# A change to a kernel

A Trainium2 kernel in Tile. Each change is traced through the code before it is run; then its result is given, and at the end why.

## The inputs

From the reference program:

~~~python
D_MODEL = 1024
BATCH = 1
SEQ = 1024
DEPTH = 2
HEAD_DIM = 64
MIX_W = D_MODEL
MIX_HALF = MIX_W // 2
FOX_HEADS = MIX_HALF // HEAD_DIM
FOX_W = FOX_HEADS * HEAD_DIM
SSD_HD = HEAD_DIM
SSD_HEADS = MIX_HALF // SSD_HD
SSD_W = SSD_HEADS * SSD_HD
SSD_GROUPS = 2
SSD_STATE = 64
SSD_CONV = 4
SSD_CONV_DIM = SSD_W + 2 * SSD_GROUPS * SSD_STATE
SSD_CHUNK = 128
SB_HEADS = MIX_HALF // HEAD_DIM
SB_W = SB_HEADS * HEAD_DIM
GLA_HEADS = 4
GLA_DV = MIX_HALF // GLA_HEADS
GLA_DK = GLA_DV // 2
GLA_RANK = 16
GLA_CHUNK = 16
GLA_GATE_NORM = 16.0
D_FF = 4 * D_MODEL
Q_BLOCK = 128
EPS = 1e-5
N_EVEN = (DEPTH + 1) // 2
N_ODD = DEPTH // 2
AB_SPLITS = (FOX_W, FOX_W, FOX_W, FOX_HEADS, SSD_W, SSD_CONV_DIM, SSD_HEADS)
AB_IN = sum(AB_SPLITS)
CD_SPLITS = (SB_W, SB_W, SB_W, GLA_HEADS * GLA_DK, GLA_HEADS * GLA_DK,
             GLA_HEADS * GLA_DV, GLA_RANK, GLA_HEADS * GLA_DV)
CD_IN = sum(CD_SPLITS)
kernel_name = 'hybrid_fox_ssd_stickbreak_gla_trunk'
~~~

The reference program's inputs, by name, type and shape:

~~~text
x: float32 [1, 1024, 1024]
norm_mix: float32 [2, 1024]
norm_mlp: float32 [2, 1024]
norm_final: float32 [1024]
w_in_ab: float32 [1, 1024, 2832]
fox_f_bias: float32 [1, 8]
ssd_conv_w: float32 [1, 4, 768]
ssd_conv_b: float32 [1, 768]
ssd_dt_bias: float32 [1, 8]
ssd_a_log: float32 [1, 8]
ssd_d: float32 [1, 8]
ssd_norm: float32 [1, 512]
w_out_ab: float32 [1, 1024, 1024]
w_in_cd: float32 [1, 1024, 3088]
gla_gate_w2: float32 [1, 16, 256]
gla_gate_b: float32 [1, 256]
gla_norm: float32 [1, 128]
w_out_cd: float32 [1, 1024, 1024]
w_mlp_up: float32 [2, 1024, 4096]
w_mlp_down: float32 [2, 4096, 1024]
~~~

## The kernel

This version passes the check below.

~~~python
from contextlib import ExitStack
import concourse.bass as bass
import concourse.tile as tile
from concourse import mybir
from concourse.masks import make_identity
from concourse._compat import with_exitstack
F32 = mybir.dt.float32
F32R = mybir.dt.float32r
I32 = mybir.dt.int32
AF = mybir.ActivationFunctionType
ALU = mybir.AluOpType
PSUM = bass.MemoryType.PSUM
DRAM = bass.MemoryType.DRAM
P = 128
T = 1024
D = 1024
NTB = T // P
NKC = D // P
HF = 512
EPS = 1e-5
BIG = 1.0e30
WH = 528
NWH = 6
NRAW = 5
NORM_ACT = (4, 6)
NB = {"mm": 3, "sc": 2, "tr": 2, "av": 1}
class Net:
    def __init__(self, tc, ctx):
        self.tc, self.nc = tc, tc.nc
        self.n = 0
        self.turn = 0
        self.free = True
        open_ = lambda **k: ctx.enter_context(tc.tile_pool(**k))
        self.const = open_(name="const", bufs=1)
        self.act = open_(name="act", bufs=1)
        self.wp = open_(name="wp", bufs=1)
        self.dram = open_(name="dram", bufs=1, space=DRAM)
        self.ps = open_(name="ps", bufs=1, space=PSUM)
        self.ident = self.t(self.const, [P, P], "ident")
        make_identity(self.nc, self.ident)
        self.mhalf = self.t(self.const, [P, 8], "mhalf")
        self.nc.vector.memset(self.mhalf, -0.5)
        self.U = self.t(self.act, [P, 2, 2, NKC, HF], "U", F32R)
        self.uh = [self.U[:, 0, i] for i in range(2)]
        self.ul = [self.U[:, 1, i] for i in range(2)]
    def t(self, pool, shape, tag, dt=F32, bufs=None):
        self.n += 1
        k = {} if bufs is None else {"bufs": bufs}
        return pool.tile(list(shape), dt, tag=tag, name=f"{tag}_{self.n}", **k)
    def mm(self):
        self.turn += 1
        x = "msmsa"[self.turn % 5] if self.free else "m"
        if x == "s":
            return self.sc()
        if x == "a":
            return self.av()
        return self.t(self.ps, [P, HF], "mm", bufs=NB["mm"])
    def sc(self):
        return self.t(self.ps, [P, HF], "sc", bufs=NB["sc"])
    def tr(self):
        return self.t(self.ps, [P, HF], "tr", bufs=NB["tr"])
    def av(self):
        return self.t(self.ps, [P, HF], "av", bufs=NB["av"])
    def split(self, hi, lo, src):
        self.nc.scalar.copy(hi, src)
        self.nc.vector.tensor_tensor(out=lo, in0=src, in1=hi.bitcast(F32), op=ALU.subtract)
    def row(self, pool, src, tag="nrow", bufs=1):
        r = self.t(pool, [P, D], tag, bufs=bufs)
        self.nc.sync.dma_start(r, src.partition_broadcast(P))
        return r
    def raw(self, srcs, a, b):
        r = self.t(self.wp, [P, WH], "raw", bufs=NRAW)[:, :a * b]
        v = r.rearrange("p (a b) -> p a b", a=a)
        for c0, c1, s in srcs:
            self.nc.sync.dma_start(v[:, :, c0:c1], s)
        return r
    def wsplit(self, src, n, pool=None):
        if pool is None:
            hi = self.t(self.wp, [P, WH], "wh", F32R, bufs=NWH)[:, :n]
            lo = self.t(self.wp, [P, WH], "wl", F32R, bufs=NWH)[:, :n]
        elif pool == "raw":
            hi, lo = (self.t(self.wp, [P, WH], "raw", F32R, bufs=NRAW)[:, :n] for _ in range(2))
        else:
            hi = self.t(pool, [P, n], "wxh", F32R, bufs=2)
            lo = self.t(pool, [P, n], "wxl", F32R, bufs=2)
        self.split(hi, lo, src)
        return hi, lo
    def parts(self, srcs, a, b, per, pool=None):
        out = []
        for i in range(0, a, per):
            r = self.raw([(c0, c1, s[:, i:i + per]) for c0, c1, s in srcs], per, b)
            x = self.wsplit(r, per * b, pool if i >= a - 2 * per else None)
            x = [y.rearrange("p (a b) -> p a b", a=per) for y in x]
            out += [(x[0][:, k], x[1][:, k]) for k in range(per)]
        return out
    def rstd(self, pool, ssq, n, w):
        nc = self.nc
        ms = self.t(pool, [P, w], "ms", bufs=2)
        nc.vector.tensor_scalar(ms, ssq, 1.0 / n, EPS, ALU.mult, ALU.add)
        rs = self.t(pool, [P, w], "rs", bufs=2)
        nc.gpsimd.tensor_tensor(rs, ms, self.mhalf[:, :w], op=ALU.pow)
        return rs
    def normed(self, pool, src, w, out):
        nc = self.nc
        ssq = self.t(pool, [P, 1], "ssq", bufs=2)
        nc.scalar.activation(out, src, AF.Square, accum_out=ssq)
        rs = self.rstd(pool, ssq, D, 1)
        nc.vector.scalar_tensor_tensor(out, src, rs, w, ALU.mult, ALU.mult)
    def norm_T(self, pool, src, w, tb, xn=None):
        nc = self.nc
        xn = self.t(pool, [P, D], "xn", bufs=2) if xn is None else xn
        self.normed(pool, src, w, xn)
        hf, o = tb // 4, (tb % 4) * P
        for g in range(2):
            ps = self.tr()
            for k in range(4):
                kc = 4 * g + k
                nc.tensor.transpose(ps[:, k * P:(k + 1) * P], xn[:, kc * P:(kc + 1) * P], self.ident)
            v = ps.rearrange("p (k t) -> p k t", k=4)
            self.split(self.uh[hf][:, 4 * g:4 * g + 4, o:o + P],
                       self.ul[hf][:, 4 * g:4 * g + 4, o:o + P], v)
    def projA(self, w, c0, evict):
        v = w[:, c0:c0 + P].rearrange("(k p) c -> p k c", p=P)
        ws = self.parts([(0, P, v)], NKC, P, 4)
        nc = self.nc
        for hf in range(2):
            ps = self.mm()
            for kc in range(NKC):
                wh, wl = ws[kc]
                for i, (a, b) in enumerate(((wh, self.uh), (wh, self.ul), (wl, self.uh))):
                    nc.tensor.matmul(ps, a, b[hf][:, kc], start=kc == 0 and i == 0,
                                     stop=kc == NKC - 1 and i == 2)
            evict(hf, ps)
    def group(self, srcs, n):
        return self.parts(srcs, NKC, n, 2)
    def mulB(self, ws, tb, n):
        nc = self.nc
        hf, o = tb // 4, (tb % 4) * P
        ps = self.mm()[:, :n]
        for kc in range(NKC):
            wh, wl = ws[kc]
            uh, ul = self.uh[hf][:, kc, o:o + P], self.ul[hf][:, kc, o:o + P]
            for i, (a, b) in enumerate(((uh, wh), (uh, wl), (ul, wh))):
                nc.tensor.matmul(ps, a, b, start=kc == 0 and i == 0,
                                 stop=kc == NKC - 1 and i == 2)
        return ps
    def whole(self, w, c0, pool):
        v = w[:, c0:c0 + HF].rearrange("(k p) c -> p k c", p=P)
        return self.parts([(0, HF, v)], NKC, HF, 1, pool)
    def qk_pair(self, w, cq, ck):
        nc = self.nc
        qs = [self.t(self.qp, [P, T], f"qs{e}", F32R) for e in range(2)]
        kh = [self.t(self.qp, [P, T], f"kh{e}", F32R) for e in range(2)]
        kl = self.t(self.qp, [P, T], "kl", F32R)
        def put_q(hf, ps):
            hs = slice(hf * HF, (hf + 1) * HF)
            for e in range(2):
                own, oth = slice(64 * e, 64 * e + 64), slice(64 - 64 * e, 128 - 64 * e)
                nc.scalar.mul(qs[e][own, hs], ps[own], 0.125)
                nc.vector.scalar_tensor_tensor(qs[e][oth, hs], ps[own], 0.125,
                                               qs[e][own, hs].bitcast(F32), ALU.mult, ALU.subtract)
        def put_k(hf, ps):
            hs = slice(hf * HF, (hf + 1) * HF)
            for e in range(2):
                own, oth = slice(64 * e, 64 * e + 64), slice(64 - 64 * e, 128 - 64 * e)
                nc.scalar.copy(kh[e][own, hs], ps[own])
                nc.scalar.copy(kh[e][oth, hs], ps[own])
                nc.vector.tensor_tensor(out=kl[own, hs], in0=ps[own],
                                        in1=kh[e][own, hs].bitcast(F32), op=ALU.subtract)
        self.projA(w, cq, put_q)
        self.projA(w, ck, put_k)
        return qs, kh, kl
    def v_tiles(self):
        return [self.t(self.qp, [P, T], "v", F32R, bufs=8).rearrange("p (h d) -> p h d", d=P)
                for _ in range(NTB)]
    def put_v(self, v, tb, h0, n, ps):
        x = ps.rearrange("p (h d) -> p h d", d=64)
        y = v[tb][:, h0:h0 + n]
        self.split(y[:, :, 0:64], y[:, :, 64:128], x)
    def attend(self, pool, p, qkt, v, rows, catT):
        nc = self.nc
        qs, kh, kl = qkt
        for e in range(2):
            h, own = 2 * p + e, slice(64 * e, 64 * e + 64)
            for hf in range(2):
                av = self.av()
                nj = 4 * hf + 4
                probs = []
                for i in range(4 * hf, nj):
                    n = (i + 1) * P
                    ts = slice(i * P, (i + 1) * P)
                    chunks = []
                    for c in range(0, n, HF):
                        m = min(HF, n - c)
                        ps = self.sc()
                        nc.tensor.matmul(ps[:, :m], qs[e][:, ts], kh[e][:, c:c + m],
                                         start=True, stop=False)
                        nc.tensor.matmul(ps[:, :m], qs[e][own, ts], kl[own, c:c + m],
                                         start=False, stop=True)
                        chunks.append((c, m, ps))
                    probs.append(rows(h, i, n, chunks))
                lag = []
                def apply(j, o, halves):
                    for k, x in enumerate(halves):
                        nc.tensor.matmul(av[:, o:], v[j][:, h], x[:, o:],
                                         start=j == 0 and k == 0, stop=j == nj - 1 and k == 1)
                for j in range(nj):
                    o = max(j - 4 * hf, 0) * P
                    ps = self.tr()
                    for i in range(max(j, 4 * hf), nj):
                        k = i - 4 * hf
                        nc.tensor.transpose(ps[:, k * P:(k + 1) * P],
                                            probs[k][:, j * P:(j + 1) * P], self.ident)
                    ph = self.t(pool, [P, HF], "ph", F32R, bufs=3)
                    pl = self.t(pool, [P, HF], "pl", F32R, bufs=3)
                    self.split(ph[:, o:], pl[:, o:], ps[:, o:])
                    lag.append((j, o, (ph, pl)))
                    if len(lag) > 2:
                        apply(*lag.pop(0))
                for x in lag:
                    apply(*x)
                lo = self.t(pool, [64, HF], "ylo", bufs=1)
                nc.scalar.copy(lo, av[64:128])
                y = self.t(pool, [64, HF], "y", bufs=1)
                nc.vector.tensor_tensor(out=y, in0=av[0:64], in1=lo, op=ALU.add)
                nc.sync.dma_start(catT[p, own, hf * HF:(hf + 1) * HF], y)
    def prob_tile(self, pool, i, n):
        return self.t(pool, [P, n], f"pr{i}", bufs=1)
    def load_cat(self, pool, tag, catT, hf):
        for kc in range(4):
            raw = self.t(pool, [P, HF], tag, bufs=2)
            self.nc.sync.dma_start(raw, catT[kc, :, hf * HF:(hf + 1) * HF])
            self.split(self.uh[hf][:, kc], self.ul[hf][:, kc], raw)
    def residual(self, hpool, res):
        h = [self.t(hpool, [P, D], f"h{tb}") for tb in range(NTB)]
        for tb in range(NTB):
            self.nc.sync.dma_start(h[tb], res[tb * P:(tb + 1) * P, :])
        return h
    def out_proj(self, h, w, done):
        nc = self.nc
        self.free = True
        v = w.rearrange("(k p) c -> p k c", p=P)
        def add(ws, tb, g):
            ps = self.mulB(ws, tb, 256)
            s = h[tb][:, g * 256:(g + 1) * 256]
            nc.vector.tensor_tensor(out=s, in0=s, in1=ps, op=ALU.add)
        def group(g, pool=None):
            return self.parts([(0, 256, v[:, :, g * 256:(g + 1) * 256])], NKC, 256, 2, pool)
        for g in range(2):
            ws = group(g)
            for tb in range(NTB):
                add(ws, tb, g)
        ws = [group(2), group(3, "raw")]
        for t in range(4):
            for g in range(2):
                for tb in (t, t + 4):
                    add(ws[g], tb, 2 + g)
            late = done(t)
        return late
    def scratch(self, pool, w):
        x = self.t(pool, [P, 2, 3, 4, HF], "E", F32R).bitcast(F32)
        x = x.rearrange("p a b (c u) t -> p (a b c) (u t)", u=2)
        self.nc.sync.dma_start(x[:, 0], w.partition_broadcast(P))
        return [x[:, i] for i in range(12)]
    def norm_S(self, pool, h, w, E):
        nc = self.nc
        row = self.row(pool, w, "q4", 4)
        F = lambda: self.t(pool, [P, HF], "f", bufs=5)
        v4 = lambda x: x.rearrange("p (k t) -> p k t", k=4)
        def pair(t):
            cs = slice(t * P, (t + 1) * P)
            def put(src, hi, lo):
                self.split(hi, lo, v4(src))
            def banks(tb, get):
                xn = self.t(pool, [P, D], "q4", bufs=4)
                self.normed(pool, h[tb], row, xn)
                out = []
                for g in range(2):
                    ps = get()
                    for k in range(4):
                        kc = 4 * g + k
                        nc.tensor.transpose(ps[:, k * P:(k + 1) * P], xn[:, kc * P:(kc + 1) * P],
                                            self.ident)
                    out.append(ps)
                return out
            b11, b21 = banks(t, self.tr)
            put(b11, self.uh[0][:, 0:4, cs], self.ul[0][:, 0:4, cs])
            put(b21, self.uh[0][:, 4:8, cs], self.ul[0][:, 4:8, cs])
            b12, b22 = banks(t + 4, self.sc)
            c12 = F()
            nc.scalar.copy(c12, b12)
            t1, t2 = F(), F()
            t34 = self.t(pool, [P, 2, HF], "q4", bufs=4) if t == 3 else (F(), F())
            t3, t4 = (t34[:, 0], t34[:, 1]) if t == 3 else t34
            def first():
                nc.vector.tensor_tensor(out=t1, in0=c12, in1=b11, op=ALU.subtract)
                nc.vector.tensor_tensor(out=t2, in0=b22, in1=t1, op=ALU.subtract)
                nc.vector.tensor_tensor(out=t3, in0=b22, in1=c12, op=ALU.subtract)
                nc.vector.tensor_tensor(out=t4, in0=b21, in1=t2, op=ALU.subtract)
                put(t2, E[:, 0, 0, :, cs], E[:, 1, 0, :, cs])
            late = [
                first,
                lambda: put(t1, self.uh[1][:, 0:4, cs], self.ul[1][:, 0:4, cs]),
                lambda: put(t3, E[:, 0, 1, :, cs], E[:, 1, 1, :, cs]),
                lambda: put(t4, E[:, 0, 2, :, cs], E[:, 1, 2, :, cs]),
                lambda: put(b22, self.uh[1][:, 4:8, cs], self.ul[1][:, 4:8, cs])]
            if t == 3:
                return late
            for f in late:
                f()
        return pair
    def mlp(self, pool, h, wu, wd, E, scratch, done, late):
        nc = self.nc
        G = 2 * P
        NG = wu.shape[1] // G
        F = lambda: self.t(pool, [P, HF], "f", bufs=5)
        U = self.U
        B11, B21 = [U[:, i, 0, 0:4] for i in range(2)], [U[:, i, 0, 4:8] for i in range(2)]
        T1, B22 = [U[:, i, 1, 0:4] for i in range(2)], [U[:, i, 1, 4:8] for i in range(2)]
        T2, T3, T4 = ([E[:, i, j] for i in range(2)] for j in range(3))
        def prod(ps, A, B):
            ah, al = (x.rearrange("p (k c) -> p k c", c=P) for x in A)
            for kc in range(4):
                for i, (a, b) in enumerate(((ah, B[0]), (ah, B[1]), (al, B[0]))):
                    nc.tensor.matmul(ps, a[:, kc], b[:, kc], start=kc == 0 and i == 0,
                                     stop=kc == 3 and i == 2)
            return ps
        def put(c, hT, hf, m):
            nc.scalar.activation(c, c, AF.Relu)
            nc.scalar.activation(c, c, AF.Square)
            self.split(hT[hf][0][:, m], hT[hf][1][:, m], c)
        def op(out, a, b, f):
            nc.vector.tensor_tensor(out=out, in0=a, in1=b, op=f)
        def late_next():
            if late:
                late.pop(0)()
        def first(g):
            src = wu[:, g * G:(g + 1) * G].rearrange("(k p) c -> p k c", p=P)
            a11 = self.raw([(0, P, src[:, 0:4, 0:P])], 4, P)
            a12 = self.raw([(0, P, src[:, 4:8, 0:P])], 4, P)
            A11, A12 = self.wsplit(a11, HF), self.wsplit(a12, HF)
            get = self.sc if g else lambda: self.t(self.ps, [P, HF], "mm", bufs=NB["mm"])
            p1 = F()
            nc.scalar.copy(p1, prod(get(), A11, B11))
            late_next()
            c11 = F()
            op(c11, p1, prod(get(), A12, B21), ALU.add)
            return src, a11, a12, p1, c11
        def rest(g, src, a11, a12, p1, c11):
            a21 = self.raw([(0, P, src[:, 0:4, P:G])], 4, P)
            a22 = self.raw([(0, P, src[:, 4:8, P:G])], 4, P)
            hT = [[self.t(pool, [P, 2, HF], "q4", F32R, bufs=4) for _ in range(2)]
                  for _ in range(2)]
            s1, s2 = F(), F()
            op(s1, a21, a22, ALU.add)
            op(s2, s1, a11, ALU.subtract)
            S2 = self.wsplit(s2, HF)
            P6 = prod(self.tr(), S2, T2)
            S1 = self.wsplit(s1, HF)
            u2 = p1
            op(u2, p1, P6, ALU.add)
            late_next()
            P5 = prod(self.tr(), S1, T1)
            put(c11, hT, 0, 0)
            s3 = F()
            op(s3, a11, a21, ALU.subtract)
            S3 = self.wsplit(s3, HF)
            late_next()
            P7 = prod(self.sc(), S3, T3)
            u3 = F()
            op(u3, u2, P7, ALU.add)
            A22 = self.wsplit(a22, HF)
            late_next()
            P4 = prod(self.av(), A22, T4)
            op(u2, u2, P5, ALU.add)
            c22 = F()
            op(c22, u3, P5, ALU.add)
            put(c22, hT, 1, 1)
            s4 = s2
            op(s4, a12, s2, ALU.subtract)
            S4 = self.wsplit(s4, HF)
            late_next()
            P3 = prod(self.tr(), S4, B22)
            op(u3, u3, P4, ALU.add)
            put(u3, hT, 0, 1)
            op(u2, u2, P3, ALU.add)
            put(u2, hT, 1, 0)
            return hT
        def weights(g):
            ws = {}
            for nh in range(2):
                for m in range(2):
                    r = self.raw([(0, HF, wd[g * G + m * P:g * G + (m + 1) * P,
                                             nh * HF:(nh + 1) * HF].unsqueeze(1))], 1, HF)
                    ws[nh, m] = self.wsplit(r, HF)
            return ws
        def down(g, hT, ws):
            last = g == NG - 1
            if last:
                S = scratch()
            order = [(nh, tb) for nh in range(2) for tb in range(NTB)]
            if last:
                order = [(nh, tb) for tb in range(NTB) for nh in range(2)]
            for nh, tb in order:
                ps = self.t(self.ps, [P, HF], "mm", bufs=NB["mm"])
                hf, o = tb // 4, (tb % 4) * P
                for m in range(2):
                    a, b = (x[:, m, o:o + P] for x in hT[hf])
                    wh, wl = ws[nh, m]
                    nc.tensor.matmul(ps, a, wh, start=m == 0, stop=False)
                    nc.tensor.matmul(ps, a, wl, start=False, stop=False)
                    nc.tensor.matmul(ps, b, wh, start=False, stop=m == 1)
                s = h[tb][:, nh * HF:(nh + 1) * HF]
                nc.vector.tensor_tensor(out=s, in0=s, in1=ps, op=ALU.add)
                if last and nh == 1:
                    done(tb, S)
        cur = first(0)
        for g in range(NG):
            hT = rest(g, *cur)
            ws = weights(g)
            if g + 1 < NG:
                cur = first(g + 1)
            down(g, hT, ws)
def fox_values(net, pool, w, v, f_bias, dt_bias, x, row):
    nc, t = net.nc, net.t
    src = w.rearrange("(k p) c -> p k c", p=P)
    cols = [[(0, 256, src[:, :, 1024:1280]), (256, 264, src[:, :, 2824:2832])],
            [(0, 264, src[:, :, 1280:1544])]]
    br = t(pool, [P, 2, 8], "br")
    nc.sync.dma_start(br[:, 0], f_bias.partition_broadcast(P))
    nc.sync.dma_start(br[:, 1], dt_bias.partition_broadcast(P))
    y = t(pool, [P, 2, NTB, 8], "gy")
    for g in range(2):
        ws = net.group(cols[g], 264)
        for tb in range(NTB):
            if g == 0:
                net.norm_T(pool, x(tb), row, tb)
            ps = net.mulB(ws, tb, 264)
            net.put_v(v, tb, 4 * g, 4, ps[:, 0:256])
            nc.vector.tensor_tensor(out=y[:, 1 - g, tb], in0=ps[:, 256:264], in1=br[:, 1 - g],
                                    op=ALU.add)
    return y
def fox_gates(net, pool, y, a_log, gd, acd, dtT, acT):
    nc, t = net.nc, net.t
    nc.vector.tensor_scalar(y[:, 0], y[:, 0], -1.0, None, ALU.mult)
    e = t(pool, [P, 2, NTB, 8], "ge")
    nc.scalar.activation(e, y, AF.Abs)
    nc.scalar.activation(e, e, AF.Exp, scale=-1.0)
    d = t(pool, [P, 2, NTB, 8], "gdn")
    nc.vector.tensor_scalar(d, e, 2.0, None, ALU.add)
    nc.vector.reciprocal(d, d)
    nc.vector.tensor_tensor(out=e, in0=e, in1=d, op=ALU.mult)
    nc.vector.tensor_tensor(out=d, in0=e, in1=e, op=ALU.mult)
    r = t(pool, [P, 2, NTB, 8], "gr")
    nc.vector.tensor_scalar(r, d, 1.0 / 17.0, None, ALU.mult)
    for k in (15, 13, 11, 9, 7, 5, 3):
        nc.vector.scalar_tensor_tensor(r, r, 1.0 / k, d, ALU.add, ALU.mult)
    nc.vector.scalar_tensor_tensor(r, r, 1.0, e, ALU.add, ALU.mult)
    nc.vector.tensor_scalar(r, r, 2.0, None, ALU.mult)
    nc.vector.scalar_tensor_tensor(r, y, 0.0, r, ALU.max, ALU.add)
    sp = t(pool, [P, NTB, 64], "gsp")
    nc.vector.memset(sp, 0.0)
    nc.vector.tensor_copy(sp[:, :, 0:8], r[:, 0])
    nc.vector.tensor_copy(sp[:, :, 32:40], r[:, 1])
    nc.vector.tensor_copy(dtT, r[:, 1])
    fs = t(pool, [64, T], "fs")
    for hf in range(2):
        ps = net.tr()
        for k in range(4):
            nc.tensor.transpose(ps[:64, k * P:(k + 1) * P], sp[:, 4 * hf + k], net.ident)
        nc.scalar.copy(fs[:, hf * HF:(hf + 1) * HF], ps[:64])
    ac = t(pool, [64, 1], "acol")
    nc.sync.dma_start(ac[32:40], a_log.unsqueeze(1))
    nc.scalar.activation(ac[32:40], ac[32:40], AF.Exp)
    nc.vector.tensor_scalar(ac[32:40], ac[32:40], -1.0, None, ALU.mult)
    nc.vector.tensor_scalar(fs[32:40], fs[32:40], ac[32:40], None, ALU.mult)
    cs = t(pool, [64, T], "gcs")
    nc.vector.tensor_tensor_scan(cs[0:8], fs[0:8], fs[0:8], 0.0, ALU.add, ALU.bypass)
    for k in range(NTB):
        a, b = cs[32:40, k * P:(k + 1) * P], fs[32:40, k * P:(k + 1) * P]
        nc.vector.tensor_tensor_scan(a, b, b, 0.0, ALU.add, ALU.bypass)
    nc.sync.dma_start(gd, cs[0:8])
    nc.sync.dma_start(acd, cs[32:40])
    ps = net.tr().rearrange("p (b c) -> p b c", c=64)
    for tb in range(NTB):
        nc.tensor.transpose(ps[:, tb, 0:8], cs[32:40, tb * P:(tb + 1) * P],
                            net.ident[32:40, 32:40])
    nc.vector.tensor_copy(acT, ps[:, :, 0:8])
def fox(net, pool, w, gd, catT, v):
    nc, t = net.nc, net.t
    gb = {}
    def load(h):
        b = t(pool, [P, T], "gb", bufs=2)
        nc.sync.dma_start(b, gd[h].partition_broadcast(P))
        return b
    def rows(h, i, n, chunks):
        b = gb[h]
        last = None
        pr = net.prob_tile(pool, i, n)
        for c, k, ps in chunks:
            g = b[:, c:c + k]
            if c + k == n:
                m = t(pool, [P, HF], "gmask", bufs=2)[:, :k]
                nc.gpsimd.affine_select(m, g, [[-1, k]], ALU.is_ge, -BIG, base=i * P - c,
                                        channel_multiplier=1)
                g = m
            acc = t(pool, [P, 1], "nmax", bufs=8)
            nc.vector.tensor_tensor_reduce(pr[:, c:c + k], ps[:, :k], g, scale=-1.0,
                                           scalar=BIG if last is None else last,
                                           op0=ALU.add, op1=ALU.min, accum_out=acc)
            last = acc
        rs = t(pool, [P, 1], "rsum", bufs=8)
        nc.scalar.activation(pr, pr, AF.Exp, bias=last, scale=-1.0, accum_out=rs)
        ri = t(pool, [P, 1], "rinv", bufs=8)
        nc.vector.reciprocal(ri, rs)
        if i in NORM_ACT:
            nc.scalar.mul(pr, pr, ri)
        else:
            nc.vector.tensor_scalar(pr, pr, ri, None, ALU.mult)
        return pr
    net.free = False
    for p in range(4):
        qkt = net.qk_pair(w, p * P, HF + p * P)
        for h in (2 * p, 2 * p + 1):
            gb[h] = load(h)
        net.attend(pool, p, qkt, v, rows, catT)
@with_exitstack
def ssd(ctx, net, gpool, pool, w, dtT, acT, acd, conv_w, conv_b, d_skip, norm_w, catT):
    nc, t = net.nc, net.t
    xt = t(pool, [P, NTB, HF], "xt")
    bt = t(pool, [P, NTB, P], "bt")
    cw = t(pool, [P, 4, 6], "cw")
    for k in range(4):
        nc.sync.dma_start(cw[:, k], conv_w[k].rearrange("(m p) -> p m", p=P))
    cb = t(pool, [P, 6], "cb")
    nc.sync.dma_start(cb, conv_b.rearrange("(m p) -> p m", p=P))
    dsk = t(pool, [P, 8], "dsk")
    nc.sync.dma_start(dsk, d_skip.partition_broadcast(P))
    nw = t(pool, [P, 4], "nw")
    nc.sync.dma_start(nw, norm_w.rearrange("(m p) -> p m", p=P))
    eac = t(pool, [P, NTB, 8], "eac")
    nc.scalar.activation(eac, acT, AF.Exp)
    nac = t(pool, [P, NTB, 8], "nac")
    nc.vector.tensor_scalar(nac, acT, -1.0, None, ALU.mult)
    keep = {4: t(pool, [P, T], "BT"), 5: t(pool, [P, T], "CT")}
    conv = net.tc.tile_pool(name="conv", bufs=1, reuse_waits="tile")
    cp = conv.__enter__()
    for m in (4, 5, 0, 1, 2, 3):
        xin = t(cp, [P, T + 4], "xin", bufs=2)
        nc.vector.memset(xin[:, 0:4], 0.0)
        net.projA(w, 2056 + m * P,
                  lambda hf, ps: nc.scalar.copy(xin[:, 4 + hf * HF:4 + (hf + 1) * HF], ps))
        acc = keep[m] if m >= 4 else t(cp, [P, T], "bc", bufs=2)
        nc.vector.tensor_scalar(acc, xin[:, 1:1 + T], cw[:, 0, m:m + 1], cb[:, m:m + 1],
                                ALU.mult, ALU.add)
        for k in range(1, 4):
            nc.vector.scalar_tensor_tensor(acc, xin[:, 1 + k:1 + k + T], cw[:, k, m:m + 1], acc,
                                           ALU.mult, ALU.add)
        sg = t(cp, [P, T], "sg", bufs=1)
        nc.scalar.activation(sg, acc, AF.Sigmoid)
        nc.vector.tensor_tensor(out=acc, in0=acc, in1=sg, op=ALU.mult)
        if m != 5:
            for hf in range(2):
                ps = net.tr()
                for k in range(4):
                    tb = 4 * hf + k
                    nc.tensor.transpose(ps[:, k * P:(k + 1) * P], acc[:, tb * P:(tb + 1) * P],
                                        net.ident)
                dst = bt[:, 4 * hf:4 * hf + 4] if m == 4 else xt[:, 4 * hf:4 * hf + 4, m * P:(m + 1) * P]
                nc.scalar.copy(dst, ps.rearrange("p (k c) -> p k c", k=4))
    bT, cT = keep[4], keep[5]
    conv.__exit__(None, None, None)
    pool = ctx.enter_context(net.tc.tile_pool(name="ssdl", bufs=1, reuse_waits="tile"))
    zw = net.whole(w, 1544, pool)
    state = t(pool, [P, 256], "state")
    nc.vector.memset(state, 0.0)
    dbc = dsk.unsqueeze(2).broadcast_to([P, 8, 64])
    for c in range(NTB):
        sl = slice(c * P, (c + 1) * P)
        acb = t(pool, [P, 8, P], "acb", bufs=2)
        nc.sync.dma_start(acb, acd[:, sl].partition_broadcast(P))
        lm = t(pool, [P, 8, P], "lm", bufs=2)
        nc.gpsimd.affine_select(lm, acb, [[0, 8], [1, P]], ALU.is_ge, -BIG, base=0,
                                channel_multiplier=-1)
        for h in range(8):
            nc.scalar.activation(lm[:, h], lm[:, h], AF.Exp, bias=nac[:, c, h:h + 1])
        cbt = [net.sc(), net.sc()]
        for g in range(2):
            nc.tensor.matmul(cbt[g][:, :P], bT[g * 64:(g + 1) * 64, sl], cT[g * 64:(g + 1) * 64, sl],
                             start=True, stop=True)
        for g in range(2):
            v = lm[:, 4 * g:4 * g + 4]
            nc.vector.tensor_tensor(out=v, in0=v,
                                    in1=cbt[g][:, :P].unsqueeze(1).broadcast_to([P, 4, P]), op=ALU.mult)
        xc = xt[:, c].rearrange("p (h q) -> p h q", q=64)
        xdt = t(pool, [P, 8, 64], "xdt", bufs=2)
        nc.gpsimd.tensor_tensor(out=xdt, in0=xc, in1=dtT[:, c].unsqueeze(2).broadcast_to([P, 8, 64]),
                                op=ALU.mult)
        yd = net.tr().rearrange("p (h q) -> p h q", q=64)
        for h in range(8):
            nc.tensor.matmul(yd[:, h], lm[:, h], xdt[:, h], start=True, stop=True)
        y = t(pool, [P, 8, 64], "sy", bufs=2)
        nc.gpsimd.tensor_tensor(out=y, in0=xc, in1=dbc, op=ALU.mult)
        nc.vector.tensor_tensor(out=y, in0=y, in1=yd, op=ALU.add)
        if c > 0:
            yo = [net.sc(), net.sc()]
            for g in range(2):
                nc.tensor.matmul(yo[g][:, :256], cT[g * 64:(g + 1) * 64, sl],
                                 state[g * 64:(g + 1) * 64], start=True, stop=True)
            tmp = t(pool, [P, 8, 64], "tmp", bufs=2)
            for g in range(2):
                gs = slice(4 * g, 4 * g + 4)
                nc.vector.tensor_tensor(
                    out=tmp[:, gs], in0=yo[g][:, :256].rearrange("p (h q) -> p h q", q=64),
                    in1=eac[:, c, gs].unsqueeze(2).broadcast_to([P, 4, 64]), op=ALU.mult)
            nc.vector.tensor_tensor(out=y, in0=y, in1=tmp, op=ALU.add)
        if c < NTB - 1:
            de = t(pool, [P, 8], "de", bufs=2)
            nc.vector.tensor_tensor(out=de, in0=acb[:, :, P - 1], in1=acT[:, c], op=ALU.subtract)
            nc.scalar.activation(de, de, AF.Exp)
            nc.vector.tensor_tensor(out=xdt, in0=xdt,
                                    in1=de.unsqueeze(2).broadcast_to([P, 8, 64]), op=ALU.mult)
            cd = t(pool, [P, 4], "cd", bufs=2)
            for g in range(2):
                nc.scalar.activation(cd[g * 64:(g + 1) * 64],
                                     acb[g * 64:(g + 1) * 64, 4 * g:4 * g + 4, P - 1], AF.Exp)
            loc = net.av()
            for g in range(2):
                nc.tensor.matmul(loc[g * 64:(g + 1) * 64, :256], bt[:, c, g * 64:(g + 1) * 64],
                                 xdt[:, 4 * g:4 * g + 4], start=True, stop=True)
            sv = state.rearrange("p (h q) -> p h q", q=64)
            nc.vector.tensor_tensor(out=sv, in0=sv, in1=cd.unsqueeze(2).broadcast_to([P, 4, 64]),
                                    op=ALU.mult)
            nc.vector.tensor_tensor(out=state, in0=state, in1=loc[:, :256], op=ALU.add)
        zp = net.mulB(zw, c, HF)
        zs = t(pool, [P, HF], "zs", bufs=2)
        nc.scalar.activation(zs, zp, AF.Sigmoid)
        nc.vector.tensor_tensor(out=zs, in0=zs, in1=zp, op=ALU.mult)
        yf = y.rearrange("p h q -> p (h q)")
        nc.vector.tensor_tensor(out=yf, in0=yf, in1=zs, op=ALU.mult)
        ssq = t(pool, [P, 2], "ssq2", bufs=2)
        for g in range(2):
            nc.scalar.activation(zs[:, g * 256:(g + 1) * 256], yf[:, g * 256:(g + 1) * 256],
                                 AF.Square, accum_out=ssq[:, g:g + 1])
        rs = net.rstd(pool, ssq, 256, 2)
        for g in range(2):
            nc.vector.tensor_scalar(yf[:, g * 256:(g + 1) * 256], yf[:, g * 256:(g + 1) * 256],
                                    rs[:, g:g + 1], None, ALU.mult)
        finish(net, pool, yf, nw, c)
        if c % 4 == 3:
            net.load_cat(pool, "zs", catT, c // 4)
def finish(net, pool, yf, nw, c):
    nc = net.nc
    ps = net.tr().rearrange("p (m l) -> p m l", l=P)
    for m in range(4):
        nc.tensor.transpose(ps[:, m], yf[:, m * P:(m + 1) * P], net.ident)
    yT = net.t(pool, [P, 4, P], "yT", bufs=1)
    nc.vector.tensor_tensor(out=yT, in0=ps, in1=nw.unsqueeze(2).broadcast_to([P, 4, P]),
                            op=ALU.mult)
    hf, o = c // 4, (c % 4) * P
    net.split(net.uh[hf][:, 4:8, o:o + P], net.ul[hf][:, 4:8, o:o + P], yT)
def stick(net, pool, w, catT, v):
    nc, t = net.nc, net.t
    def rows(h, i, n, chunks):
        b = net.prob_tile(pool, i, n)
        if i < 4:
            r = t(pool, [P, HF + 1], "rr0", bufs=2)[:, :n + 1]
        else:
            r = t(pool, [P, T + 1], "rr1", bufs=2)[:, :n + 1]
        for c, k, ps in chunks:
            nc.scalar.activation(r[:, c:c + k], ps[:, :k], AF.Sigmoid, scale=-1.0)
            nc.scalar.activation(b[:, c:c + k], ps[:, :k], AF.Sigmoid)
        nc.vector.memset(r[:, n:n + 1], 1.0)
        for x, f in ((r, 1.0), (b, 0.0)):
            d = x[:, i * P:n]
            nc.gpsimd.affine_select(d, d, [[-1, P]], ALU.is_gt, f, base=0, channel_multiplier=1)
        s = r[:, :n][:, ::-1]
        nc.vector.tensor_tensor_scan(s, s, s, 1.0, ALU.mult, ALU.bypass)
        nc.vector.tensor_tensor(out=b, in0=b, in1=r[:, 1:n + 1], op=ALU.mult)
        return b
    net.free = False
    for p in range(4):
        qkt = net.qk_pair(w, p * P, HF + p * P)
        net.attend(pool, p, qkt, v, rows, catT)
@with_exitstack
def gla(ctx, net, w, gate_w2, gate_b, gla_norm, lmask, catT):
    nc, t = net.nc, net.t
    four = lambda tag, bufs=1: t(net.qp, [P, T], tag, bufs=bufs)
    gv = [four(x).rearrange("p (b c) -> p b c", b=2) for x in ("qs0", "qs1", "kh0", "kh1")]
    v = [gv[tb // 2][:, tb % 2] for tb in range(NTB)]
    ctx1 = net.tc.tile_pool(name="glg", bufs=1, reuse_waits="tile")
    gp = ctx1.__enter__()
    src = w.rearrange("(k p) c -> p k c", p=P)
    glt = t(gp, [P, NTB, 16], "glt")
    for g in range(2):
        ws = net.group([(0, 264, src[:, :, 2048 + 264 * g:2312 + 264 * g])], 264)
        for tb in range(NTB):
            ps = net.mulB(ws, tb, 264)
            if g == 0:
                nc.vector.tensor_copy(v[tb][:, 0:264], ps)
            else:
                nc.scalar.copy(v[tb][:, 264:512], ps[:, 0:248])
                nc.vector.tensor_copy(glt[:, tb], ps[:, 248:264])
    gl = t(gp, [16, T], "glow")
    for hf in range(2):
        ps = net.tr()
        for k in range(4):
            nc.tensor.transpose(ps[:16, k * P:(k + 1) * P], glt[:, 4 * hf + k], net.ident)
        nc.scalar.copy(gl[:, hf * HF:(hf + 1) * HF], ps[:16])
    w2 = t(gp, [16, 256], "gw2")
    nc.sync.dma_start(w2, gate_w2)
    H, gq, gk = ([four("v", 8) for _ in range(2)] for _ in range(3))
    aT = [four("v", 8).rearrange("p (h c l) -> p h c l", h=2, c=4) for _ in range(2)]
    nb = t(gp, [P, 2], "gnb")
    nc.sync.dma_start(nb, gate_b.rearrange("(i p) -> p i", p=P))
    nc.vector.tensor_scalar(nb, nb, -1.0, None, ALU.mult)
    for i in range(2):
        for hf in range(2):
            hs = slice(hf * HF, (hf + 1) * HF)
            ps = net.sc()
            nc.tensor.matmul(ps, w2[:, i * P:(i + 1) * P], gl[:, hs], start=True, stop=True)
            y = t(gp, [P, HF], "gy", bufs=2)
            nc.scalar.activation(y, ps, AF.Identity, scale=-1.0, bias=nb[:, i:i + 1])
            e = t(gp, [P, HF], "ge", bufs=2)
            nc.scalar.activation(e, y, AF.Abs)
            nc.scalar.activation(e, e, AF.Exp, scale=-1.0)
            nc.scalar.activation(e, e, AF.Ln, bias=1.0)
            nc.vector.scalar_tensor_tensor(y, y, 0.0, e, ALU.max, ALU.add)
            for k in range(4):
                a = y[:, k * P:(k + 1) * P]
                nc.vector.tensor_tensor_scan(H[i][:, hf * HF + k * P:hf * HF + (k + 1) * P], a, a,
                                             0.0, ALU.add, ALU.bypass)
    ctx1.__exit__(None, None, None)
    pool = ctx.enter_context(net.tc.tile_pool(name="glr", bufs=1, reuse_waits="tile"))
    msk = four("kl").rearrange("p (a l) -> p a l", l=P)
    nc.sync.dma_start(msk, lmask.rearrange("l s t -> s l t"))
    nw = t(pool, [P, 4], "gnw")
    for i in range(4):
        nc.sync.dma_start(nw[:, i:i + 1], gla_norm.unsqueeze(1))
    for i in range(2):
        net.projA(w, 1536 + i * P,
                  lambda hf, ps: nc.scalar.mul(gq[i][:, hf * HF:(hf + 1) * HF], ps, 0.125))
        net.projA(w, 1792 + i * P,
                  lambda hf, ps: nc.scalar.copy(gk[i][:, hf * HF:(hf + 1) * HF], ps))
    zw = net.whole(w, 2576, pool)
    state = t(pool, [P, 2, P], "gstate")
    nc.vector.memset(state, 0.0)
    IG = 1.0 / 16.0
    for hf in range(2):
        hs = slice(hf * HF, (hf + 1) * HF)
        qd = [t(pool, [P, 4, P], f"qd{i}", bufs=1) for i in range(2)]
        kd = [t(pool, [P, 4, P], f"kd{i}", bufs=1) for i in range(2)]
        el = [t(pool, [P, 4], f"el{i}", bufs=1) for i in range(2)]
        for i in range(2):
            q4, k4, H4 = (x[i][:, hs].rearrange("p (c l) -> p c l", l=P) for x in (gq, gk, H))
            for lev in range(7):
                b = 64 >> lev
                nb2 = HF // (2 * b)
                hv, qv, kv = (x[i][:, hs].rearrange("p (n c) -> p n c", c=2 * b)
                              for x in (H, gq, gk))
                M = t(pool, [P, HF], "gM", bufs=2)
                mv = M.rearrange("p (n c) -> p n c", c=2 * b)
                nc.vector.tensor_tensor(out=mv, in0=hv,
                                        in1=hv[:, :, b - 1:b].broadcast_to([P, nb2, 2 * b]),
                                        op=ALU.subtract)
                nc.scalar.activation(mv[:, :, 0:b], mv[:, :, 0:b], AF.Exp, scale=IG)
                nc.scalar.activation(mv[:, :, b:], mv[:, :, b:], AF.Exp, scale=-IG)
                nc.vector.tensor_tensor(out=mv[:, :, 0:b], in0=mv[:, :, 0:b], in1=kv[:, :, 0:b],
                                        op=ALU.mult)
                nc.vector.tensor_tensor(out=mv[:, :, b:], in0=mv[:, :, b:], in1=qv[:, :, b:],
                                        op=ALU.mult)
                for hh in range(2):
                    h, lo = 2 * i + hh, hh * 64
                    ps = net.sc().rearrange("p (c l) -> p c l", l=P)
                    for c in range(4):
                        m = M[lo:lo + 64, c * P:(c + 1) * P]
                        nc.tensor.matmul(ps[:, c], m, m, start=True, stop=True)
                    mk = msk[:, lev].unsqueeze(1).broadcast_to([P, 4, P])
                    if lev == 0:
                        nc.vector.tensor_tensor(out=aT[i][:, hh], in0=ps, in1=mk, op=ALU.mult)
                    else:
                        nc.vector.copy_predicated(aT[i][:, hh], mk.bitcast(I32), ps)
            for hh in range(2):
                h, lo = 2 * i + hh, hh * 64
                ps = net.sc().rearrange("p (c l) -> p c l", l=P)
                for c in range(4):
                    cs = slice(hf * HF + c * P, hf * HF + (c + 1) * P)
                    nc.tensor.matmul(ps[:, c], gk[i][lo:lo + 64, cs], gq[i][lo:lo + 64, cs],
                                     start=True, stop=True)
                mk = msk[:, 7].unsqueeze(1).broadcast_to([P, 4, P])
                nc.vector.copy_predicated(aT[i][:, hh], mk.bitcast(I32), ps)
            nc.scalar.activation(qd[i], H4, AF.Exp, scale=-IG)
            nc.vector.tensor_tensor(out=qd[i], in0=qd[i], in1=q4, op=ALU.mult)
            nc.vector.tensor_tensor(out=kd[i], in0=H4, in1=H4[:, :, P - 1:P].broadcast_to([P, 4, P]),
                                    op=ALU.subtract)
            nc.scalar.activation(kd[i], kd[i], AF.Exp, scale=IG)
            nc.vector.tensor_tensor(out=kd[i], in0=kd[i], in1=k4, op=ALU.mult)
            nc.scalar.activation(el[i], H4[:, :, P - 1], AF.Exp, scale=-IG)
        for c in range(4):
            cc = 4 * hf + c
            o = [net.tr().rearrange("p (h l) -> p h l", l=P) for _ in range(2)]
            for h in range(4):
                i, lo = h // 2, (h % 2) * 64
                vv = v[cc][:, h * P:(h + 1) * P]
                nc.tensor.matmul(o[h % 2][:, i], aT[i][:, h % 2, c], vv, start=True, stop=cc == 0)
                if cc > 0:
                    nc.tensor.matmul(o[h % 2][:, i], qd[i][lo:lo + 64, c], state[lo:lo + 64, i],
                                     start=False, stop=True)
            os = t(pool, [P, HF], "os", bufs=2)
            ov = os.rearrange("p (i e l) -> p e i l", e=2, l=P)
            for e in range(2):
                nc.scalar.copy(ov[:, e], o[e][:, 0:2])
            if cc < NTB - 1:
                kt = net.sc()
                for i in range(2):
                    nc.tensor.transpose(kt[:, i * P:(i + 1) * P], kd[i][:, c], net.ident)
                ks = t(pool, [P, 256], "ks", bufs=2)
                nc.scalar.copy(ks, kt[:, :256])
                loc = net.av()
                for h in range(4):
                    i, lo = h // 2, (h % 2) * 64
                    nc.tensor.matmul(loc[lo:lo + 64, i * P:(i + 1) * P], ks[:, h * 64:(h + 1) * 64],
                                     v[cc][:, h * P:(h + 1) * P], start=True, stop=True)
                for i in range(2):
                    nc.vector.scalar_tensor_tensor(state[:, i], state[:, i], el[i][:, c:c + 1],
                                                   loc[:, i * P:(i + 1) * P], ALU.mult, ALU.add)
            zp = net.mulB(zw, cc, HF)
            zs = t(pool, [P, HF], "zs", bufs=2)
            nc.scalar.activation(zs, zp, AF.Sigmoid)
            nc.vector.tensor_tensor(out=zs, in0=zs, in1=zp, op=ALU.mult)
            ssq = t(pool, [P, 4], "ssq4", bufs=2)
            sq = t(pool, [P, HF], "sq", bufs=1)
            for h in range(4):
                nc.scalar.activation(sq[:, h * P:(h + 1) * P], os[:, h * P:(h + 1) * P], AF.Square,
                                     accum_out=ssq[:, h:h + 1])
            rs = net.rstd(pool, ssq, P, 4)
            for h in range(4):
                s = slice(h * P, (h + 1) * P)
                nc.vector.scalar_tensor_tensor(os[:, s], os[:, s], rs[:, h:h + 1], zs[:, s],
                                               ALU.mult, ALU.mult)
            finish(net, pool, os, nw, cc)
        net.load_cat(pool, "zs", catT, hf)
@with_exitstack
def trunk(ctx: ExitStack, tc: tile.TileContext, x, norm_mix, norm_mlp, norm_final, w_in_ab,
          fox_f_bias, ssd_conv_w, ssd_conv_b, ssd_dt_bias, ssd_a_log, ssd_d, ssd_norm, w_out_ab,
          w_in_cd, gla_gate_w2, gla_gate_b, gla_norm, w_out_cd, w_mlp_up, w_mlp_down, lmask, out):
    net = Net(tc, ctx)
    nc, t = net.nc, net.t
    x, out = x[0], out[0]
    gd = t(net.dram, [8, T], "gd")
    acd = t(net.dram, [8, T], "acd")
    catT = [t(net.dram, [NKC, P, T], f"catT{i}") for i in range(2)]
    hd = t(net.dram, [T, D], "hd")
    with tc.tile_pool(name="g0", bufs=1, reuse_waits="tile") as gpool:
        w = w_in_ab[0]
        dtT, acT = t(gpool, [P, NTB, 8], "dtT"), t(gpool, [P, NTB, 8], "acT")
        with tc.tile_pool(name="m0v", bufs=1, reuse_waits="tile") as net.qp:
            v = net.v_tiles()
            with tc.tile_pool(name="n0", bufs=1, reuse_waits="tile") as pool:
                def load(tb):
                    if tb not in xt:
                        xt[tb] = t(pool, [P, D], "xload", bufs=3)
                        nc.sync.dma_start(xt[tb], x[tb * P:(tb + 1) * P, :])
                    return xt[tb]
                xt = {}
                load(0)
                row = net.row(pool, norm_mix[0])
                y = fox_values(net, pool, w, v, fox_f_bias[0], ssd_dt_bias[0], load, row)
                fox_gates(net, pool, y, ssd_a_log[0], gd, acd, dtT, acT)
            with tc.tile_pool(name="m0a", bufs=1, reuse_waits="tile") as pool:
                fox(net, pool, w, gd, catT[0], v)
        hp = tc.tile_pool(name="h0", bufs=1, reuse_waits="tile")
        hpool = hp.__enter__()
        h = net.residual(hpool, x)
        with tc.tile_pool(name="m0s", bufs=1, reuse_waits="tile") as pool:
            ssd(net, gpool, pool, w, dtT, acT, acd, ssd_conv_w[0], ssd_conv_b[0], ssd_d[0], ssd_norm[0],
                catT[0])
        with tc.tile_pool(name="f0", bufs=1, reuse_waits="tile") as pool:
            E = t(pool, [P, 2, 3, 4, HF], "E", F32R)
            late = net.out_proj(h, w_out_ab[0], net.norm_S(pool, h, norm_mlp[0], E))
            scratch = lambda: net.scratch(pool, norm_mix[1])
            def done(tb, S):
                net.norm_T(pool, h[tb], S[0], tb, S[1 + tb])
                nc.sync.dma_start(hd[tb * P:(tb + 1) * P, :], h[tb])
            net.mlp(pool, h, w_mlp_up[0], w_mlp_down[0], E, scratch, done, late)
        hp.__exit__(None, None, None)
    w = w_in_cd[0]
    with tc.tile_pool(name="m1v", bufs=1, reuse_waits="tile") as net.qp:
        v = net.v_tiles()
        src = w.rearrange("(k p) c -> p k c", p=P)
        for g in range(2):
            ws = net.group([(0, 256, src[:, :, 1024 + 256 * g:1280 + 256 * g])], 256)
            for tb in range(NTB):
                net.put_v(v, tb, 4 * g, 4, net.mulB(ws, tb, 256))
        with tc.tile_pool(name="m1a", bufs=1, reuse_waits="tile") as pool:
            stick(net, pool, w, catT[1], v)
        gla(net, w, gla_gate_w2[0], gla_gate_b[0], gla_norm[0], lmask, catT[1])
    with tc.tile_pool(name="h1", bufs=1, reuse_waits="tile") as hpool:
        h = net.residual(hpool, hd)
        with tc.tile_pool(name="f1", bufs=1, reuse_waits="tile") as pool:
            E = t(pool, [P, 2, 3, 4, HF], "E", F32R)
            late = net.out_proj(h, w_out_cd[0], net.norm_S(pool, h, norm_mlp[1], E))
            scratch = lambda: net.scratch(pool, norm_final)
            def done(tb, S):
                net.normed(pool, h[tb], S[0], S[1 + tb])
                nc.sync.dma_start(out[tb * P:(tb + 1) * P, :], S[1 + tb])
            net.mlp(pool, h, w_mlp_up[1], w_mlp_down[1], E, scratch, done, late)
_INS = ['x', 'norm_mix', 'norm_mlp', 'norm_final', 'w_in_ab', 'fox_f_bias', 'ssd_conv_w',
        'ssd_conv_b', 'ssd_dt_bias', 'ssd_a_log', 'ssd_d', 'ssd_norm', 'w_out_ab', 'w_in_cd',
        'gla_gate_w2', 'gla_gate_b', 'gla_norm', 'w_out_cd', 'w_mlp_up', 'w_mlp_down']
def level_masks():
    import numpy as np
    s, t = np.arange(P)[:, None], np.arange(P)[None, :]
    out = []
    for lev in range(7):
        b = 64 >> lev
        same = s // (2 * b) == t // (2 * b)
        out.append(same & (s % (2 * b) < b) & (t % (2 * b) >= b))
    out.append(s == t)
    return np.stack(out).astype(np.float32)
def kernel(**inputs):
    import numpy as np
    import concourse.bacc as bacc
    from concourse.bass_utils import run_bass_kernel_spmd
    nc = bacc.Bacc("TRN2", target_bir_lowering=False, num_devices=1)
    arrays, args = {}, []
    for name in _INS + ["lmask"]:
        a = level_masks() if name == "lmask" else np.ascontiguousarray(inputs[name])
        arrays[f"in_{name}"] = a
        args.append(nc.dram_tensor(f"in_{name}", a.shape, mybir.dt.from_np(a.dtype),
                                   kind="ExternalInput").ap())
    args.append(nc.dram_tensor("out_0", (1, T, D), F32, kind="ExternalOutput").ap())
    with tile.TileContext(nc) as tc:
        trunk(tc, *args)
    r = run_bass_kernel_spmd(nc, [arrays], core_ids=[0])
    return r.results[0]["out_0"]
~~~

## The check

Each version is built for the chip and then run in the instruction-level simulator with its race detector on. The run must end, and the outputs must be finite and agree with the reference within bounds. A version can fail by a data race, a semaphore race, a deadlock, NaN or inf, wrong values, a read of memory that it has not written, or a refusal by the build. The simulator fills memory that was never written with NaN and refuses most reads of bytes that still belong to an earlier tile. Tile gives a tile its slot at its first write; tiles of one tag take their slots in the order in which the code first writes them, while other ready work may be reordered; a deadlock over slots is found when the kernel is built.

## Change 1, to the kernel above

~~~diff
--- before.py
+++ after.py
@@ -295,12 +295,13 @@
             def first():
                 nc.vector.tensor_tensor(out=t1, in0=c12, in1=b11, op=ALU.subtract)
                 nc.vector.tensor_tensor(out=t2, in0=b22, in1=t1, op=ALU.subtract)
+                put(t2, E[:, 0, 0, :, cs], E[:, 1, 0, :, cs])
+            def second():
+                put(t1, self.uh[1][:, 0:4, cs], self.ul[1][:, 0:4, cs])
+                nc.vector.tensor_tensor(out=t4, in0=b21, in1=t2, op=ALU.subtract)
                 nc.vector.tensor_tensor(out=t3, in0=b22, in1=c12, op=ALU.subtract)
-                nc.vector.tensor_tensor(out=t4, in0=b21, in1=t2, op=ALU.subtract)
-                put(t2, E[:, 0, 0, :, cs], E[:, 1, 0, :, cs])
             late = [
-                first,
-                lambda: put(t1, self.uh[1][:, 0:4, cs], self.ul[1][:, 0:4, cs]),
+                first, second,
                 lambda: put(t3, E[:, 0, 1, :, cs], E[:, 1, 1, :, cs]),
                 lambda: put(t4, E[:, 0, 2, :, cs], E[:, 1, 2, :, cs]),
                 lambda: put(b22, self.uh[1][:, 4:8, cs], self.ul[1][:, 4:8, cs])]
@@ -331,6 +332,7 @@
             self.split(hT[hf][0][:, m], hT[hf][1][:, m], c)
         def op(out, a, b, f):
             nc.vector.tensor_tensor(out=out, in0=a, in1=b, op=f)
+        mm = lambda: self.t(self.ps, [P, HF], "mm", bufs=NB["mm"])
         def late_next():
             if late:
                 late.pop(0)()
@@ -339,10 +341,9 @@
             a11 = self.raw([(0, P, src[:, 0:4, 0:P])], 4, P)
             a12 = self.raw([(0, P, src[:, 4:8, 0:P])], 4, P)
             A11, A12 = self.wsplit(a11, HF), self.wsplit(a12, HF)
-            get = self.sc if g else lambda: self.t(self.ps, [P, HF], "mm", bufs=NB["mm"])
+            get = self.sc if g else mm
             p1 = F()
             nc.scalar.copy(p1, prod(get(), A11, B11))
-            late_next()
             c11 = F()
             op(c11, p1, prod(get(), A12, B21), ALU.add)
             return src, a11, a12, p1, c11
@@ -355,12 +356,13 @@
             op(s1, a21, a22, ALU.add)
             op(s2, s1, a11, ALU.subtract)
             S2 = self.wsplit(s2, HF)
+            late_next()
             P6 = prod(self.tr(), S2, T2)
             S1 = self.wsplit(s1, HF)
             u2 = p1
             op(u2, p1, P6, ALU.add)
             late_next()
-            P5 = prod(self.tr(), S1, T1)
+            P5 = prod(self.tr() if g else mm(), S1, T1)
             put(c11, hT, 0, 0)
             s3 = F()
             op(s3, a11, a21, ALU.subtract)
~~~

### Trace

1. Hunks in order.
- `norm_S`: `first` keeps t1, t2 and the put of t2. A new `second` puts t1, then computes t4, then t3. `late` still has five entries.
- `mlp`: a lambda `mm` gives a PSUM tile of tag "mm", 3 slots.
- `first(g)`: `get` uses `mm`, and `late_next()` between the two products goes.
- `rest`: a `late_next()` is added after S2, before P6; P5 takes "mm" when g is 0, else "tr".

2. Are all late pieces still called before their data is used? In g=0 the calls now stand after S2, after u2, after S3, after A22 and after S4, five in all. Call 1 writes T2 columns 384:512 before P6. Call 2 writes T1 before P5, call 3 T3 before P7, call 4 T4 before P4, and call 5 B22 before P3. P1 and P2 read only B11 and B21, which pair(3) fills itself. Values are sound.

3. PSUM, g=0. "tr" holds b11 and b21. P6 needs one slot: b11 is freed by its put and the t1 op. P5 no longer asks for b21's slot. "mm" carries P1, P2, P5: three slots, P1 and P2 read early. "sc" holds b12 and b22; P7 takes b12's slot after the copy to c12. P3 takes a "tr" slot after P6 or b21. No cycle arises from PSUM alone.

4. Operands: t3 = b22 - c12 reads one PSUM tensor, and t4 = b21 - t2 reads one. Both are legal under the Trainium skill's PSUM page, which allows VectorE one PSUM tensor input. The new order of t4 and t3 writes disjoint halves of `t34` when t is 3.

5. Tag "f", 5 slots, for pairs 0 to 2: first writes are c12, t1, t2, t4, t3. Five tiles are live at most, and each is released by its put before the next pair needs them all. This closes.

6. Tag "f" from pair(3) on, old order: c12, p1, t1, t2, c11 fill five. s1 then takes c12's slot, released by the t3 op inside `first`. s2 takes t2's slot after its put and the t4 op. Every release stood earlier in the code.

7. New order of first writes: c12 (pair 3), p1, c11, s1, s2, then t1, t2, later s3. The first five fill all five slots. Who can release one for t1?
- c12: read by the t1 op and by the t3 op in `second`.
- p1: becomes `u2`, live to `put(u2, hT, 1, 0)`, and needs P6, which needs T2 from t2.
- c11: last read in `put(c11, hT, 0, 0)`.
- s2: is `s4`, live to the split for S4.
- s1: last read by the S1 split, later in the code but ready, with "wh" only at its fourth tile of six.
So t1 can be served only if the S1 split is moved ahead.

8. Suppose that happens. t2 then needs a slot. t1 cannot give its own, as `t2 = b22 - t1` reads it. s2 waits for S4, whose "wh" turn follows S3, whose source s3 comes after t2 in tag "f". p1 still waits for t2 through P6.

9. c11's put first writes `hT[0]` in tag "q4", whose turn follows `t34`. The first write of `t34` in the code is now t4, and `op(t4)` reads t2. c12 needs the t3 op, which also writes `t34`. Before the change t3 was the first write of `t34` and needed only b22 and c12. Could t3 run ahead of t4 and take the slot? Its inputs are ready; if the slot is bound to the tile's first write in code, t3 waits for t4, t4 for t2, and t2 for c12's slot. The printed lines do not settle whether t3 may take the slot instead.

10. "q4" otherwise: row and two xn tiles are freed, hT[0] takes two slots, and `put(c22, hT, 1, 1)` follows call 4, which releases `t34`. Raw tiles a11, a12, a21, a22 use four of five slots. Both close.

11. Weighing: data, PSUM and operands hold. The full "f" tag at t1 is certain, with every release later in the code. Escape needs two reorderings, S1's split before t1 and t3 before t4. The forecast is a slot deadlock found at build, with some chance that the scheduler finds that path.

Verdict before the run: it deadlocks (chance of passing: 20 in 100).

### Result

The version deadlocked.

~~~text
DeadlockException: Deadlock detected!
Tile E_2440_11214 (needed by I-11215, InstDMACopy from kernel.py::263) is waiting for a slot of tag 'E' of pool 'f0' (bufs=1); all of that tag's slots are held by E_1283_5084.
Tile f_1430_6238 (needed by I-6299, InstTensorTensor from kernel.py::297) is waiting for a slot of tag 'f' of pool 'f0' (bufs=5); all of that tag's slots are held by f_1428_6235, f_1429_6237, f_1438_6252, f_1440_6267, f_1449_6291.
Tile raw_1474_6432 (needed by I-6433, InstDMACopy from kernel.py::75) is waiting for a slot of tag 'raw' of pool 'wp' (bufs=5); all of that tag's slots are held by raw_1432_6240, raw_1442_6282, raw_1443_6284, raw_1468_6420, raw_1471_6426.
If the tiles on a line above must be live at the same time, raise bufs= for their tag or give some of them another tag.
  line 935, in kernel: with tile.TileContext(nc) as tc:
~~~

## Trying a fix

Steps 8 and 9 found it: f_1430_6238 is t2, blocked at line 297; f_1428, f_1429, f_1438, f_1440 and f_1449 are c12, t1, p1, c11 and s2. The t3 line now stands behind t2, and t3 did not run to release c12. Lines E and raw follow from that.

~~~diff
--- before.py
+++ after.py
@@ -295,4 +295,5 @@
             def first():
                 nc.vector.tensor_tensor(out=t1, in0=c12, in1=b11, op=ALU.subtract)
+                nc.vector.tensor_tensor(out=t3, in0=b22, in1=c12, op=ALU.subtract)
                 nc.vector.tensor_tensor(out=t2, in0=b22, in1=t1, op=ALU.subtract)
                 put(t2, E[:, 0, 0, :, cs], E[:, 1, 0, :, cs])
@@ -300,5 +301,4 @@
                 put(t1, self.uh[1][:, 0:4, cs], self.ul[1][:, 0:4, cs])
                 nc.vector.tensor_tensor(out=t4, in0=b21, in1=t2, op=ALU.subtract)
-                nc.vector.tensor_tensor(out=t3, in0=b22, in1=c12, op=ALU.subtract)
             late = [
                 first, second,
~~~

With t3 ahead of t2, `t34` is first written from b22 and c12 alone, and c12's slot goes to t2. The put of t1 then frees a slot for s3. The first slot for t1 still relies on the S1 split running early, but the message shows that it did: s1 is not among the holders. Values are unchanged. A later cycle in "f", "q4" or "tr" is the remaining risk, and looks small. Chance of passing: 85 in 100.

The patched version passed the check.

The run confirms that t3 ahead of t2 breaks the cycle in tag "f", and that the rest passes the check; the patched version was not run on a chip. The patch cures the fault for the check. It gives up part of the change: t3 goes back into `first`, before the put of t2. The slot for t1 still depends on work running before its place in the code, but the try is too narrow in naming the S1 split alone. The t3 op no longer follows t2, so it can bind `t34` early; the put of c11 may then get its "q4" slots and run ahead as well, which would release c11. Both layers use this code, so no other place needs mending.

## Why change 1 failed

The deciding rule, which the check states, is that a tile gets its slot at its first write and that tiles of one tag are first written in code order; with it goes Tile's order for accesses to one bank of a PSUM tile (the Tile page's P10), which keeps the t3 op's read of b22 behind the t2 op's. In the passing kernel t1 and t2 were written before c11, and the t3 op stood in `first`, so c12 was released inside `first`.

On a chip. The build stops while the instructions are being ordered, so no program exists and nothing reaches a chip.

The trace in hindsight. Steps 7 to 9 decided it: the full "f" tag at t1, the S1 split as the only way on, then t2 with no slot left. On step 9's doubt, the result shows only that the t3 op did not go ahead of the t4 op to release c12. It also bears out step 11's first reordering, which did happen and was not enough. In the patched version the second is no longer needed, as the t3 op now stands before both the t2 op and the t4 op.

Step 5 is false in "each is released by its put": c12 has no put and is released by the t3 op, and t2 is still read after its put, by the t4 op in `second`, which releases it.

To carry over. When a deferred piece is moved past later allocations of the same tag, list that tag's first writes in the new order and find a release for each slot. Check too whether swapping two ops changes which one first writes a shared tile.
